# Conditioned block with mLSTM, gated convolution branch and convolutional feed-forward network

A Trainium2 kernel in Tile, and a series of changes to it. Each change is traced through the code, then its result is given.

The kernel runs 640 tokens of width 1024 through an mLSTM branch, a convolution branch and a gated feed-forward network, with conditioned normalisation between them. Products with the streamed weights run on TensorE into PSUM as three passes over high and low parts of each operand, and 18 of the 22 blocks of the feed-forward down projection use seven-product block forms. Weights arrive by DMA in `st` tiles and are split by ScalarE and VectorE into `wh` and `wl` tiles, while most activations live in the 38 slots of tag `A`. Side work is held in generators and background lanes, which `_Order` resumes between matmuls from a model of engine times. This fixes the order in which instructions are written; semaphores between engines are generated.

## The inputs

The reference program's inputs, by name, type and shape:

~~~text
x_prompt: float32 [1, 128, 1024]
x_sample: float32 [1, 512, 1024]
c: float32 [1, 1024]
state_C: float32 [1, 1, 2, 4, 128, 128]
state_n: float32 [1, 1, 2, 4, 128]
state_m: float32 [1, 1, 2, 4]
c_ctx: float32 [1024]
w_ada: float32 [1, 1024, 6144]
b_ada: float32 [1, 6144]
norm1_g: float32 [1, 1024]
w_in: float32 [1, 1024, 5136]
b_in: float32 [1, 5136]
mlstm_norm_g: float32 [1, 512]
w_proj_a: float32 [1, 512, 1024]
conv_dw_w: float32 [1, 31, 512]
conv_dw_b: float32 [1, 512]
conv_ln_g: float32 [1, 512]
conv_ln_b: float32 [1, 512]
w_proj_b: float32 [1, 512, 1024]
w_out: float32 [1, 1024, 1024]
norm2_g: float32 [1, 1024]
w_up: float32 [1, 1024, 5632]
ffn_dw_w: float32 [1, 3, 3, 2816]
ffn_dw_b: float32 [1, 2816]
w_down: float32 [1, 2816, 1024]
final_norm_g: float32 [1024]
~~~

## The kernel

This version passes the check below. Parts that the changes do not touch are left out, as marked.

~~~python
from contextlib import ExitStack
import numpy as np
import concourse.bass as bass
import concourse.tile as tile
from concourse import mybir
from concourse._compat import with_exitstack
F32 = mybir.dt.float32
F32R = mybir.dt.float32r
BF16 = mybir.dt.bfloat16
AF = mybir.ActivationFunctionType
ALU = mybir.AluOpType
P = 128
D = 1024
KD = D // P
NCTX = 128
NLAT = 512
T = NCTX + NLAT
TH = T // 2
NH = 4
NCH = T // P
CONV_W = 31
PADW = 15
TF = 656
D_FF = 2816
NF = D_FF // P
NFH = NF // 2
GRID_W = 64
ROWP = GRID_W + 1
NROW = NLAT // GRID_W
GF = NCTX + 1 + NROW * ROWP
EPS = 1e-6
QS = float(P) ** -0.5
BIG = 1e30
_COLS = {}
_n = 0
for _name, _w in [("c", 16), ("b_ada", 48), ("norm1_g", 8), ("b_q", 4), ("b_k", 4), ("b_o", 4), ("b_gi", 1),
                  ("b_gf", 1), ("b_ua", 4), ("b_ub", 4), ("b_ga", 8), ("b_gb", 8), ("mlstm_g", 4),
                  ("conv_b", 4), ("ln_g", 4), ("ln_b", 4), ("conv_w", 4 * CONV_W), ("norm2_g", 8),
                  ("ffn_b", NF), ("ffn_w", NF * 9), ("final_g", 8), ("m0", 1)]:
    _COLS[_name] = (_n, _n + _w)
    _n += _w
NCOLS = _n
NSEL = 128 + 128 + 4 + 8 + 8
NMASK = 2 * 128
ROUNDS = [list(range(6 * r, 6 * r + 6)) for r in range(3)]
LASTF = list(range(18, NF))
UPS = [list(range(0, 7)), list(range(7, 13)), list(range(13, 19)), list(range(19, NF))]
NPR = 3
FORMS = ["A11", "S1", "S2", "A12", "S3", "S4", "A22"]
READS = [("S1", "S3", "A22"), ("A11", "S2", "A12", "S3", "S4")]
FW_ = NPR * P
NA = 38
NA2 = 21
NAD = 4
HOLE = 600.0
NB = 15
NC2 = 11
SLACK = 450.0
ROOM = 400.0
COLD = 0.0
TL = 384
SLACK_FFN = -1000.0
MARGIN = 0.0
NFST = 256
NAD1 = 6
NST = 3
NWT = 3
FIRST = [("u", 0), ("u", 4), ("g", 0), ("k", 0)]
ORDER = [("u", 0), ("g", 0), ("k", 0), ("q", 0), ("k", 1), ("q", 1), ("u", 1), ("v", 0), ("u", 2), ("u", 3),
         ("k", 2), ("q", 2), ("k", 3), ("q", 3), ("v", 1), ("o", 0), ("o", 1), ("o", 2), ("o", 3)]
BRANCH = [(w[0], int(w[1])) for w in
# ... lines 72 to 115 left out
GB = 8
BLOCKS, HELD, PAIRS = _blocks()
NSTART = 2
NGRP = -(-len(BLOCKS) // GB)
UNITS = []
# ... lines 121 to 125 left out
UNIT_AT = {_u: _i for _i, _u in enumerate(UNITS)}
class _Timed:
    def __init__(self, eng, order, key):
        self._eng, self._order, self._key = eng, order, key
    def __getattr__(self, name):
        fn = getattr(self._eng, name)
        def call(*args, **kw):
            ops = [a for a in (*args, *kw.values()) if hasattr(a, "tensor")]
            if self._key == "V":
                self._order.before(ops)
            self._order.issue(self._key, name, ops, args, kw)
            return fn(*args, **kw)
        return call
class _Order:
    LAT = 150.0
    SETS = {AF.Sqrt: 0, AF.Exp: 1, AF.Tanh: 1, AF.Ln: 2, AF.Gelu_apprx_tanh: 3}
# ... lines 142 to 155 left out
    def now(self):
        return self.free.get("PE", 0.0)
    @staticmethod
    def _size(ap):
        n = 1
        for d in ap.shape[1:]:
            n *= d
        return n
    def cost(self, key, name, ops, args, kw):
        n = self._size(ops[0])
        if key == "PE":
# ... lines 167 to 187 left out
        return ops[0].shape[0] * n * 4 / 360.0
    def issue(self, key, name, ops, args, kw):
        out, ins = ops[0], ops[1:]
        acc = kw.get("accum_out")
# ... lines 192 to 204 left out
        if self.line is not None and key in ("V", "S", "G"):
            self.line[0] = max(self.line[0], done)
    def ring(self, key, tile_, bufs):
        names = self.rings.setdefault(key, [])
        names.append(tile_.tensor.name)
        if len(names) > bufs:
            self.avail[names[-1]] = self.used.get(names[-1 - bufs], 0.0)
        return tile_
    def force(self, t):
        while not t[2]:
            self._go(t)
    def before(self, ops):
        while self.idle_work() and not self.filling:
            t = max(self.ready.get(a.tensor.name, 0.0) for a in ops[1:] or ops)
            if t < self.free.get("V", 0.0) + HOLE:
                break
            self.fill()
    def spawn(self, gen):
        t = [0.0, gen, False]
        self.side.append(t)
        self._go(t)
        return t
    def _go(self, t):
        outer, self.line = self.line, t
        t[0] = self.now
        try:
            wait = next(t[1])
            t[0] = max(t[0] if wait is None else wait, self.now + 50.0)
        except StopIteration:
            t[2] = True
            self.side.remove(t)
        self.line = outer
    def until(self, *tiles):
        while True:
            t = max(self.ready.get(a.tensor.name, 0.0) for a in tiles) + MARGIN
            if t <= self.now:
                return
            yield t
    def room(self, key):
        while self.free.get(key, 0.0) > self.now + ROOM:
            yield self.free[key] - ROOM
    def step(self):
        for t in list(self.side):
            if not t[2] and t[0] <= self.now:
                self._go(t)
        while self.idle_work() and self.free.get("V", 0.0) < self.now + (SLACK if min(self.bg) < 20 else self.slack):
            self.fill()
    def finish_one(self):
        first = min((s for s in self.side if s is not self.line), key=lambda s: s[0])
        self.free["PE"] = max(self.now, first[0])
        self._go(first)
        self.step()
    def finish(self, *tasks):
        for t in tasks:
            while not t[2]:
                self.finish_one()
    def idle_work(self):
        return any(lane < 20 or not self.hold for lane in self.bg)
    def later(self, tag, fn, lane=0):
        self.bg.setdefault(lane, []).append((tag, fn))
    def fill(self):
        outer, self.line = self.line, None
        self.filling = True
        lane = min(self.bg, key=lambda k: k // 10)
        work = self.bg.pop(lane)
        work.pop(0)[1]()
        if work:
            self.bg[lane] = work
        self.line = outer
        self.filling = False
    def waits(self, tag):
        return any(t == tag for work in self.bg.values() for t, _ in work)
    def need(self, tag):
        while self.waits(tag):
            self.fill()
@with_exitstack
# ... lines 281 to 296 left out
):
    nc = tc.nc
    od = _Order()
    V, S, G, PE, Q = (_Timed(e, od, k) for e, k in ((nc.vector, "V"), (nc.scalar, "S"), (nc.gpsimd, "G"),
                                                    (nc.tensor, "PE"), (nc.sync, "Q")))
    cp = ctx.enter_context(tc.tile_pool(name="cp", bufs=1))
    ap = ctx.enter_context(tc.tile_pool(name="ap", bufs=NA))
    sp = ctx.enter_context(tc.tile_pool(name="sp", bufs=NST))
    wp = ctx.enter_context(tc.tile_pool(name="wp", bufs=NWT))
    sm = ctx.enter_context(tc.tile_pool(name="sm", bufs=2))
    pools = {}
    def psum_pools(nmm, nps):
        if pools:
            pools["stack"].close()
        pools["stack"] = st = ExitStack()
        pools["nmm"], pools["nps"] = nmm, nps
        od.rings.clear()
        pools["mm"] = st.enter_context(tc.tile_pool(name=f"mm{nmm}", bufs=nmm, space=bass.MemoryType.PSUM))
        pools["ps"] = st.enter_context(tc.tile_pool(name=f"ps{nps}", bufs=nps, space=bass.MemoryType.PSUM))
    psum_pools(2, 4)
    ctx.enter_context(tc.manual_schedule())
    first = ExitStack()
    adp = first.enter_context(tc.tile_pool(name="adp", bufs=2 * NAD1))
    def A(shape, dt=F32, name="a"):
        return ap.tile(shape, dt, tag="A", name=name)
    def small(shape, name):
        if shape[1] >= 64:
            return A(shape, name=name)
        return sm.tile(shape, F32, tag=name, name=name)
    def mm_ps():
        return od.ring("mm", pools["mm"].tile([P, 2, 512], F32, tag="mm", name="mm"), pools["nmm"])
    def ps():
        return od.ring("ps", pools["ps"].tile([P, 512], F32, tag="ps", name="ps"), pools["nps"])
    def halves(t):
        return t[:, 0:T].rearrange("p (h n) -> p h n", h=2)
    HALF = [slice(0, TH), slice(TH, T)]
    cols = cp.tile([P, NCOLS], F32, name="cols")
    sel = cp.tile([P, NSEL], F32, name="sel")
    ident = sel[:, 0:128]
    adasel = sel[:, 128:256]
    sel8 = sel[:, 260:268]
    def col(name, i=0):
        a = _COLS[name][0] + i
        return cols[:, a:a + 1]
    def colr(name):
        a, b = _COLS[name]
        return cols[:, a:b]
    bidx = {b: i for i, b in enumerate(BLOCKS)}
    stage = {}
    ready = {}
    lines = {}
    live = {}
    raws = {}
    def load(g, must=True):
        if g in stage or g in ready or g in raws or g >= NGRP:
            return
        while len(live) >= NST:
            if not must:
                return
            od.force(next(t for t in lines.values() if not t[2]))
        t = od.ring("st", sp.tile([P, GB * P], F32, tag="st", name="wst"), NST)
        n = 2 * FW_ if g in PAIRS or g - 1 in PAIRS else GB * P
        Q.dma_start(t[:, 0:n], w_d[g, :, 0:n])
        stage[g] = t
        live[g] = 1 if n == GB * P else len(READS[g not in PAIRS])
    def prep(g):
        if g in ready or g >= NGRP:
            return
        load(g)
        src = stage.pop(g)
        hi = od.ring("wh", wp.tile([P, GB * P], F32R, tag="wh", name="wh"), NWT)
        lo = od.ring("wl", wp.tile([P, GB * P], F32R, tag="wl", name="wl"), NWT)
        def parts():
            yield from od.until(src)
            S.activation(hi, src, AF.Copy)
            yield
            V.tensor_sub(lo, src, hi.bitcast(F32))
            live.pop(g)
        ready[g] = (hi, lo)
        lines[g] = od.spawn(parts())
    sums_, form_at = {}, {}
    def prep_form(g, j):
        u = ("f", g, j)
        if u in form_at:
            return
        for gg in (g, g + 1):
            if gg not in raws:
                load(gg)
                raws[gg] = stage.pop(gg)
        t2, t1 = raws[g], raws[g + 1]
        a21, a22, a11, a12 = t2[:, 0:FW_], t2[:, FW_:2 * FW_], t1[:, 0:FW_], t1[:, FW_:2 * FW_]
        tag = ("wh", "wl")[UNIT_AT[u] % 2]
        w = od.ring(tag, wp.tile([P, GB * P], F32R, tag=tag, name=tag), NWT)
        hi, lo = w[:, 0:FW_], w[:, 512:512 + FW_]
        nm = FORMS[j]
        def parts():
            yield from od.until(t1, t2)
            if nm[0] == "A":
                src = {"A11": a11, "A12": a12, "A22": a22}[nm]
            else:
                while nm in ("S2", "S4") and (g, {"S2": "S1", "S4": "S2"}[nm]) not in sums_:
                    yield
                src = sums_[g, nm] = A([P, FW_], name="sf")
                if nm == "S1":
                    V.tensor_add(src, a21, a22)
                else:
                    x, y = {"S2": (sums_.get((g, "S1")), a11), "S3": (a11, a21), "S4": (a12, sums_.get((g, "S2")))}[nm]
                    V.tensor_sub(src, x, y)
                if nm in ("S2", "S4"):
                    sums_.pop((g, {"S2": "S1", "S4": "S2"}[nm]))
                if nm in ("S3", "S4"):
                    sums_.pop((g, nm))
                yield
            S.activation(hi, src, AF.Copy)
            yield
            V.tensor_sub(lo, src, hi.bitcast(F32))
            for gg in (g, g + 1):
                if nm in READS[gg - g]:
                    live[gg] -= 1
                    if not live[gg]:
                        live.pop(gg)
        if nm == "A22":
            raws.pop(g), raws.pop(g + 1)
        form_at[u] = (hi, lo)
        lines[u] = od.spawn(parts())
    def ahead(i):
        room = 2 * NWT
        while i < len(UNITS):
            kind, g, j = UNITS[i]
            room -= 2 if kind == "c" else 1
# ... lines 427 to 434 left out
        while i < len(UNITS) and n < NST - 1:
            kind, g, j = UNITS[i]
            for gg in (g,) if kind == "c" else (g, g + 1):
                if n < NST - 1 and gg not in raws:
                    load(gg, False)
                    n += 1
            i += 1 if kind == "c" else len(FORMS) - j
    def form(g, j):
        u = ("f", g, j)
        ahead(UNIT_AT[u])
        od.force(lines.pop(u))
        return form_at[u]
    state = {"g": -1}
    def W(b, width=P):
        g, o = divmod(bidx[b], GB)
        if g > state["g"]:
            state["g"] = g
            held = HELD.get(g)
            if g < NSTART or held is not None:
                for gg in range(g, g + NWT if held is None else held):
                    prep(gg)
                if g >= NSTART:
                    for gg in range(g + NWT, g + NWT + NST - 1):
                        load(gg)
            else:
                ahead(UNIT_AT["c", g, 0])
        if g in lines:
            od.force(lines.pop(g))
        hi, lo = ready[g]
        return hi[:, o * P:o * P + width], lo[:, o * P:o * P + width]
    def three(out, whl, xhl, first, last, shared=0, again=False):
        (wh, wl), (xh, xl) = whl, xhl
        for i, (o, s) in enumerate(out):
            PE.matmul(o, lhsT=wh, rhs=xh[:, s], start=first and (i, shared) != (0, 2), stop=False,
                      skip_group_check=again)
        od.step()
        for o, s in out:
            PE.matmul(o, lhsT=wh, rhs=xl[:, s], start=False, stop=False, skip_group_check=again)
        od.step()
        for i, (o, s) in enumerate(out):
            PE.matmul(o, lhsT=wl, rhs=xh[:, s], start=False, stop=last and (i, shared) != (0, 1),
                      skip_group_check=again)
        od.step()
    def mtile(mat, m, ks, xs, pt=None, first=True, last=True):
        pt = mm_ps() if pt is None else pt
        outs = [(pt[:, h, 0:TH], HALF[h]) for h in range(2)]
        for i, k in enumerate(ks):
            three(outs, W((mat, k, m)), xs[i], first and i == 0, last and i == len(ks) - 1)
        return pt
    def views(pt, t, rows=slice(0, P)):
        if isinstance(pt, list):
            return [(a[rows], t[:, s]) for a, s in pt]
        return [(pt[rows, :, 0:TH], halves(t))]
    def split(src, name, hi=None, lo=None):
        hi = A([P, T], F32R, name + "h") if hi is None else hi
        lo = A([P, T], F32R, name + "l") if lo is None else lo
        S.activation(hi, src, AF.Copy)
        V.tensor_sub(lo, src, hi.bitcast(F32))
        return hi, lo
    ones32 = cp.tile([P, 32], F32, name="ones32")
    V.memset(ones32, 1.0)
    epsc = cp.tile([P, 1], F32, name="epsc")
    V.memset(epsc, EPS)
    bgrp = T // 4
    def colsum_into(pc, tile_, n, first, last):
        for g in range(4):
            PE.matmul(pc[32 * g:32 * g + 32, 0:n], lhsT=ones32, rhs=tile_[:, g * n:(g + 1) * n],
                      start=first, stop=last, tile_position=(0, 32 * g))
    def bcast(r, n):
        out = []
        for h in range(2):
            pt = ps()
            for j in range(2):
                g = 2 * h + j
                PE.matmul(pt[:, j * n:(j + 1) * n], lhsT=sel[:, 256 + g:257 + g].to_broadcast([P, P]), rhs=r,
                          start=True, stop=True)
            out.append(pt[:, 0:2 * n])
        return out
    def rstd(src, w, scale, name):
        y = small([P, w], name + "y")
        S.activation(y, src, AF.Sqrt, scale=scale, bias=epsc)
        v = small([P, w], name + "v")
        V.tensor_scalar(v, src, scale, EPS, op0=ALU.mult, op1=ALU.add)
        V.reciprocal(y, y)
        t = small([P, w], name + "t")
        V.tensor_mul(t, y, y)
        V.scalar_tensor_tensor(t, t, -0.5, v, op0=ALU.mult, op1=ALU.mult)
        V.scalar_tensor_tensor(y, t, 1.5, y, op0=ALU.add, op1=ALU.mult)
        return y
    def sqrt_table():
        t = small([P, 1], "warm")
        S.activation(t, epsc, AF.Sqrt)
# ... lines 527 to 535 left out
    def ada1_load(j):
        t = [adp.tile([P, 4, 256], F32, tag="ad1", name="adst") for _ in range(2)]
        for i in range(2):
            Q.dma_start(t[i], ada1_d[j, :, 4 * i:4 * i + 4, :])
        adst[j] = t
# ... lines 541 to 557 left out
    sc_pad = cp.tile([P, KD, 32], F32, name="sc_pad")
    V.memset(sc_pad, 0.0)
    V.tensor_scalar(sc_pad[:, :, 0:2], th.rearrange("p (k c) -> p k c", c=2), 0.5, None, op0=ALU.mult)
    mods = cp.tile([P, 48, 2], F32, name="mods")
    sc1p = cp.tile([P, 8], F32, name="sc1p")
    V.tensor_scalar(sc1p, colr("b_ada")[:, 8:16], 1.0, None, op0=ALU.add)
    halfc = cp.tile([P, 40], F32, name="halfc")
    HC = {}
# ... lines 566 to 571 left out
    r1 = rstd(pc[:, 0:bgrp], bgrp, 1.0 / D, "rs")
    def hcol(name, i):
        return halfc[:, HC[name] + i:HC[name] + i + 1]
    a1 = cp.tile([P, 8, 2], F32, name="a1")
# ... lines 576 to 640 left out
    def tile_of(nm, m):
        return pu[FIRST.index((nm, m))] if (nm, m) in FIRST else mtile(nm, m, range(KD), hs)
    def glu(m):
# ... lines 644 to 653 left out
        G.memset(g[:, T + PADW:TF], 0.0)
        od.spawn(glu_out(m, t, y, g))
    def glu_out(m, t, y, g):
        yield from od.until(t)
        V.scalar_tensor_tensor(g[:, 0:NCTX], t[:, 0:NCTX], 1.0, y[:, 0:NCTX], op0=ALU.add, op1=ALU.mult)
        V.scalar_tensor_tensor(g[:, NCTX + PADW:T + PADW], t[:, NCTX:T], 1.0, y[:, NCTX:T],
                               op0=ALU.add, op1=ALU.mult)
        add_conv(m, g)
    z = [None] * 4
    MID = CONV_W // 2
    def conv_tap(m, g, j):
        d = j - MID
        w = col("conv_w", m * CONV_W + j)
        if d == 0:
            z[m] = A([P, TF], name="z")
            V.tensor_scalar(z[m], g, w, col("conv_b", m), op0=ALU.mult, op1=ALU.add)
        else:
            a, b = max(0, -d), TF - max(0, d)
            V.scalar_tensor_tensor(z[m][:, a:b], g[:, a + d:b + d], w, z[m][:, a:b],
                                   op0=ALU.mult, op1=ALU.add)
    def add_conv(m, g):
        for j in [MID] + [j for j in range(CONV_W) if j != MID]:
            od.later("conv", lambda m=m, g=g, j=j: conv_tap(m, g, j), 10 + m % 2)
        conv_in.append(m)
    conv_in = []
    modp = cp.tile([P, 32, 2, 2], F32, name="modp")
    cb = []
    def ada_cond():
        for c in range(2):
            for i in range(2):
                t = A2([P, 512], name="cb")
                Q.dma_start(t, crow_d[c:c + 1, 512 * i:512 * i + 512].to_broadcast([P, 512]))
                e = A2([P, 512], name="cbt")
                S.activation(e, t, AF.Tanh, scale=0.5)
                cb.append(t)
                od.later("cond", lambda t=t, e=e: V.scalar_tensor_tensor(t, e, 1.0, t, op0=ALU.add, op1=ALU.mult), 20)
    adq = {}
    def ada_load(n):
        if n < 64:
            t, i = divmod(n, 2)
            st = adp2.tile([P, 512], F32, tag="ad", name="ad")
            Q.dma_start(st, ada2_d[t, :, 512 * i:512 * i + 512])
            adq[n] = st
    def ada_tile(n, c):
        t, i = divmod(n, 2)
        if n not in adq:
            ada_load(n)
        st = adq[n]
        junk = sm.tile([P, 512], BF16, tag="junk", name="junk", bufs=2)
        V.scalar_tensor_tensor(junk, st, 0.5, cb[2 * c + i], op0=ALU.mult, op1=ALU.mult,
                               accum_out=modp[:, t, i, c:c + 1])
        if c == 1:
            adq.pop(n)
            ada_load(n + NAD)
    def ada_done(a, b):
        V.tensor_add(mods[:, 16 + a:16 + b, :], modp[:, a:b, 0, :], modp[:, a:b, 1, :])
        V.tensor_add(mods[:, 16 + a:16 + b, :], mods[:, 16 + a:16 + b, :],
                     colr("b_ada")[:, 16 + a:16 + b].unsqueeze(2).to_broadcast([P, b - a, 2]))
    mid = ExitStack()
    mc = mid.enter_context(tc.tile_pool(name="mc", bufs=1))
    bp = mid.enter_context(tc.tile_pool(name="bp", bufs=NB))
    cp2 = mid.enter_context(tc.tile_pool(name="cp2", bufs=NC2))
    vp = mid.enter_context(tc.tile_pool(name="vp", bufs=2 * NCH))
    P1 = P + 1
    def B(shape, name):
        return bp.tile(shape, F32, tag="B", name=name)
    def C2(shape, name):
        return cp2.tile(shape, F32, tag="C", name=name)
    kT = {}
    qT = {}
    bqs = cp.tile([P, 4], F32, name="bqs")
    V.tensor_scalar(bqs, colr("b_q"), QS, None, op0=ALU.mult)
    def kq_tile(nm, m):
        pt = tile_of(nm, m)
        t = A([P, T], name=nm)
        for src, dst in views(pt, t):
            if nm == "k":
                S.activation(dst, src, AF.Identity, bias=col("b_k", m))
            else:
                S.activation(dst, src, AF.Identity, scale=QS, bias=bqs[:, m:m + 1])
        (kT if nm == "k" else qT)[m] = t
# ... lines 735 to 737 left out
    for p in range(2):
        for c in range(NCH):
            t = vp.tile([P, 2, P1], F32, tag="v", name="va")
# ... lines 741 to 743 left out
    def v_tile(p):
        for c in range(NCH):
            o = mm_ps()[:, 0, 0:256]
            tok = slice(c * P, (c + 1) * P)
            for k in range(KD):
                three([(o, slice(0, 256))], (hs[k][0][:, tok], hs[k][1][:, tok]), W(("v", k, 2 * p), 256),
                      k == 0, k == KD - 1)
            V.tensor_tensor(va[p, c][:, :, 0:P], o.rearrange("p (a b) -> p a b", a=2),
                            vb[:, 256 * p:256 * p + 256].rearrange("p (a b) -> p a b", a=2), op=ALU.add)
        vdone.append(p)
    GR = 64
    FW, BW = slice(0, 4), slice(32, 36)
    ca = mc.tile([P, NCH, P], F32, name="ca")
    ej = mc.tile([P, NCH, GR], F32, name="ej")
    decb = mc.tile([P, 8, NCH], F32, name="decb")
    ones64 = mc.tile([GR, P], F32, name="ones64")
    V.memset(ones64, 1.0)
    MR = A([P, T], F32R, name="MR")
    IR = A([P, T], F32R, name="IR")
    def gates(pg):
# ... lines 764 to 783 left out
        M = A([GR, T], name="M")
# ... lines 785 to 852 left out
    Ca = mc.tile([P, 8, P + 1], F32, name="Ca")
# ... lines 854 to 856 left out
    maskb = mc.tile([P, 2, 4, P], BF16, name="maskb")
    for d in range(2):
        V.tensor_copy(maskb[:, d], mk0[:, d * P:(d + 1) * P].unsqueeze(1).to_broadcast([P, 4, P]))
    identb = mc.tile([P, P], BF16, name="identb")
    V.tensor_copy(identb, ident)
    selM = mc.tile([P, 8], F32R, name="selM")
# ... lines 863 to 866 left out
    PR = {}
# ... lines 868 to 911 left out
    def scan(p, d):
        kq, E, qp = PR[p]
        hd = (2 * p, 2 * p + 1)
        order = list(range(NCH)) if d == 0 else [0] + list(range(NCH - 1, 0, -1))
        row = 32 * d
        def pre(c, last):
            V.tensor_mul(E[c][:, d], kq[c][:, 1], E[c][:, d])
            if last:
                return None
            kw = C2([P, 2, P], "kw")
            for i, h in enumerate(hd):
                V.tensor_scalar(kw[:, i, :], kq[c][:, 0, i, :], ca[:, c, GR + row + h:GR + row + h + 1], None,
                                op0=ALU.mult)
            return kw
        kw = pre(order[0], False)
        for n, c in enumerate(order):
            last = n == NCH - 1
            yield
            yield from od.until(E[c], va[p, c], Ca, *([] if last else [kw]))
            if not last:
                pk = ps()
                for i, h in enumerate(hd):
                    PE.matmul(pk[:, i * P1:(i + 1) * P1], lhsT=kw[:, i, :], rhs=va[p, c][:, i, :], start=True,
                              stop=True)
            pn = ps()
            for i, h in enumerate(hd):
# ... lines 938 to 949 left out
            rd = sm.tile([P, 2], F32, tag="rd", name="rd", bufs=4)
# ... lines 951 to 968 left out
    def square(p, c):
        yield from od.until(hf_[p, c])
        sq = C2([P, 2, P], "hsq")
        for i in range(2):
            S.activation(sq[:, i, :], hf_[p, c][:, i, :], AF.Square, accum_out=sa_[p][:, c, i:i + 1])
# ... lines 974 to 1021 left out
    def conv_norm():
        while len(conv_in) < 4 or od.waits("conv"):
            yield
        yield from od.until(*z)
# ... lines 1026 to 1048 left out
        for m in range(4):
            yield from od.room("V")
            ts_.append(od.spawn(conv_out(m, rb)))
            yield
        while not all(t[2] for t in ts_):
            yield
    def conv_out(m, rb):
        for h in range(2):
            s = slice(2 * nz * h, 2 * nz * (h + 1))
            V.tensor_mul(z[m][:, s], z[m][:, s], rb[h])
        yield
        V.tensor_scalar(z[m], z[m], hcol("ln_g", m), hcol("ln_b", m), op0=ALU.mult, op1=ALU.add)
        yield
        t = A([P, TF], name="zt")
        S.activation(t, z[m], AF.Tanh)
        yield
        y = A([P, T], name="zy")
        V.scalar_tensor_tensor(y[:, 0:NCTX], t[:, 0:NCTX], 1.0, z[m][:, 0:NCTX], op0=ALU.add, op1=ALU.mult)
        V.scalar_tensor_tensor(y[:, NCTX:T], t[:, NCTX + PADW:T + PADW], 1.0, z[m][:, NCTX + PADW:T + PADW],
                               op0=ALU.add, op1=ALU.mult)
        hi, lo = zs[m] = A([P, T], F32R, "zh"), A([P, T], F32R, "zl")
        yield
        S.activation(hi, y, AF.Copy)
        yield
        V.tensor_sub(lo, y, hi.bitcast(F32))
    sgt = {}
    def gate_tile(nm, m):
        pt = mtile(nm, m, range(KD), hs)
        t = A2([P, T], name=nm) if m in (2, 3) else A([P, T], name=nm)
        S.activation(halves(t), pt[:, :, 0:TH], AF.Tanh, scale=0.5, bias=hcol("b_" + nm, m))
        sgt[nm, m] = t
    def o_tile(m):
        pt = mtile("o", m, range(KD), hs)
        t = A([P, T], name="sgo")
        S.activation(halves(t), pt[:, :, 0:TH], AF.Tanh, scale=0.5, bias=hcol("b_o", m))
        V.tensor_scalar(t, t, 1.0, hcol("mlstm_g", m), op0=ALU.add, op1=ALU.mult)
        sgo[m] = t
    t_gates = t_ml = None
    for nm, m in ORDER:
        if nm == "g":
            t_gates = od.spawn(gates(tile_of("g", 0)))
            t_ml = od.spawn(mlstm())
            t_cn = od.spawn(conv_norm())
        elif nm == "u":
            glu(m)
# ... lines 1094 to 1101 left out
    def A2(shape, dt=F32, name="b"):
        return ap2.tile(shape, dt, tag="B", name=name)
    def close_mid():
# ... lines 1105 to 1108 left out
        ap2 = ctx.enter_context(tc.tile_pool(name="ap2", bufs=NA2))
        adp2 = ctx.enter_context(tc.tile_pool(name="adp2", bufs=NAD))
# ... lines 1111 to 1120 left out
    def project(m, nm, src):
        pt = mtile(nm, m, range(4), src)
        t = sgt["ga" if nm == "pa" else "gb", m]
        V.scalar_tensor_tensor(halves(t), halves(t), 1.0, pt[:, :, 0:TH], op0=ALU.add, op1=ALU.mult)
    for nm, m in BRANCH:
        if nm == "g":
            gate_tile("ga", m)
            gate_tile("gb", m)
        elif nm == "a":
            if m == 0:
                close_mid()
            project(m, "pa", hA)
        else:
            if m == 0:
                od.finish(t_cn)
                psum_pools(3, 2)
            project(m, "pb", zs)
            a, b = sgt.pop(("ga", m)), sgt.pop(("gb", m))
            V.tensor_add(a, a, b)
            mg.append(split(a, "mg", A2([P, T], F32R, "mgh"), A2([P, T], F32R, "mgl")))
    def pieces(s):
        return [(c, max(a, s.start), min(b, s.stop)) for c, a, b in ((0, 0, NCTX), (1, NCTX, T))
                if max(a, s.start) < min(b, s.stop)]
    def mhalf(mat, m, ks, xs, s, pt=None, first=True, last=True):
        pt = mm_ps()[:, 0, 0:s.stop - s.start] if pt is None else pt
        for i, k in enumerate(ks):
            three([(pt, s)], W((mat, k, m)), xs[i], first and i == 0, last and i == len(ks) - 1)
        return pt
    def residual(xj, pt, gate, s):
        for c, a, b in pieces(s):
            V.scalar_tensor_tensor(xj[:, a:b], pt[:, a - s.start:b - s.start], gate[:, c:c + 1], xj[:, a:b],
                                   op0=ALU.mult, op1=ALU.add)
    x2 = []
    for m in range(8):
        t = A([P, T], name="x2")
        Q.dma_start(t, xT[m])
        x2.append(t)
    def square_sum(m, s, sums, name):
        sq = A([P, s.stop - s.start], name=name)
        S.activation(sq, x2[m][:, s], AF.Square)
        if m in (0, KD - 1):
            sums.append(sq)
            return
        yield from od.until(sq)
        V.tensor_add(sums[0], sums[0], sq)
    def sums_in(sums, adds, n):
        while not all(t[2] for t in adds):
            yield
        pc = ps()
        for i in range(2):
            yield from od.until(sums[i])
            colsum_into(pc, sums[i], n, i == 0, i == 1)
        return pc[:, 0:n]
    def bcast_part(r):
        pt = ps()
        n = r.shape[1]
        for g in range(4):
            PE.matmul(pt[:, g * n:(g + 1) * n], lhsT=sel[:, 256 + g:257 + g].to_broadcast([P, P]), rhs=r,
                      start=True, stop=True)
        return pt[:, 0:4 * n]
    a2 = cp.tile([P, 8, 2], F32, name="a2")
    h2 = []
    def norm2(h, sums, adds):
        pc = yield from sums_in(sums, adds, TH // 4)
        if h == 0:
# ... lines 1186 to 1217 left out
    g1h = cp.tile([P, 8, 2], F32, name="g1h")
# ... lines 1219 to 1237 left out
    g2c = mods[:, 40:48, :]
    def lat_rows(t):
        return t[:, NCTX + 1:GF].rearrange("p (r w) -> p r w", w=ROWP)
    acts = {}
    def ffn_tap(f, g, acc, i):
        L0 = NCTX + 1
        dh, dw = TAPS[i]
        off = dh * ROWP + dw
        if dh == 0:
            a, b = max(0, -dw), GF - max(0, dw)
        else:
            a, b = max(L0, L0 - dh * ROWP), min(GF, GF - dh * ROWP)
            b = min(b, GF - off)
        V.scalar_tensor_tensor(acc[:, a:b], g[:, a + off:b + off], col("ffn_w", 9 * f + 4 + 3 * dh + dw),
                               acc[:, a:b], op0=ALU.mult, op1=ALU.add)
    TAPS = [(0, 0)] + [(dh, dw) for dh in (0, -1, 1) for dw in (-1, 0, 1) if dh or dw]
    accs = {}
    t_act = {}
    def ffn_gate(f, pgt):
        od.need(("ffn", f - 2))
        g = gb_[f % 2]
        S.activation(g[:, 0:NCTX], pgt[:, 0, 0:NCTX], AF.Copy)
        S.activation(lat_rows(g)[:, 0:3, 0:GRID_W], pgt[:, 0, NCTX:TH].rearrange("p (r w) -> p r w", w=GRID_W), AF.Copy)
        S.activation(lat_rows(g)[:, 3:8, 0:GRID_W], pgt[:, 1, 0:TH].rearrange("p (r w) -> p r w", w=GRID_W), AF.Copy)
        accs[f] = acc = A([P, TF], name="acc")
        S.activation(acc[:, 0:GF], g[:, 0:GF], AF.Identity, scale=col("ffn_w", 9 * f + 4), bias=col("ffn_b", f))
        for i in range(1, 9):
            od.later(("ffn", f), lambda i=i: ffn_tap(f, g, acc, i), f % 2)
    def ffn_out(f, pvt):
        while od.waits(("ffn", f)):
            yield
        acc = accs.pop(f)
        yield from od.until(acc)
        ge = A([P, T], name="ge")
        S.activation(ge[:, 0:NCTX], acc[:, 0:NCTX], AF.Gelu_apprx_tanh)
        S.activation(ge[:, NCTX:T].rearrange("p (r w) -> p r w", w=GRID_W), lat_rows(acc)[:, :, 0:GRID_W],
                     AF.Gelu_apprx_tanh)
        yield
        V.tensor_mul(halves(ge), halves(ge), pvt[:, :, 0:TH])
        if f in LASTF:
            hi, lo = A2([P, T], F32R, "ah"), A2([P, T], F32R, "al")
            yield
            S.activation(hi, ge, AF.Copy)
            yield
            V.tensor_sub(lo, ge, hi.bitcast(F32))
            acts[f] = (hi, lo)
            return
        yield
        yield from pair_forms(f, ge)
    xf, ges, xlive = {}, {}, [0]
    def x_form(p, nm, src):
        if xlive[0] < (NA2 if g2_in else NA2 - 4):
            t = A2([P, 2, TH], F32R, "xf")
            xlive[0] += 1
            xa2.append(p // 3)
        else:
            t = A([P, 2, TH], F32R, "xf")
        S.activation(t[:, 0, :], src, AF.Copy)
        yield
        V.tensor_sub(t[:, 1, :], src, t[:, 0, :].bitcast(F32))
        xf[p, nm] = (t[:, 0, :], t[:, 1, :])
    xa2, g2_in = [], []
    def pair_forms(f, ge):
        p = f // 2
        b1, b2 = ge[:, HALF[0]], ge[:, HALF[1]]
# ... lines 1303 to 1316 left out
        for nm, src in (("T2", t[:, 1, :]), ("B21", b1), ("T3", u[:, 0, :]), ("B22", b2), ("T4", u[:, 1, :])):
            yield from x_form(p, nm, src)
    def ffn_act(f, pvt):
        t_act[f] = od.spawn(ffn_out(f, pvt))
    def ffn_tile(f):
        ffn_gate(f, mtile("up", f, range(KD), h2))
        if f - 2 in t_act:
            od.finish(t_act[f - 2])
        ffn_act(f, mtile("up", NF + f, range(KD), h2))
    def act(f):
        od.finish(t_act[f])
        return acts[f]
    def dn(fn, mat, m, fs, *args, **kw):
        pt = kw.pop("pt", None)
        first, last = kw.pop("first", True), kw.pop("last", True)
        for i, f in enumerate(fs):
            pt = fn(mat, m, [f], [act(f)], *args, pt=pt, first=first and i == 0, last=last and i == len(fs) - 1)
        return pt
    od.slack = SLACK_FFN
    first3 = [0, NF, 1]
    pts = [mm_ps() for _ in first3]
    for h in range(2):
        mat, rng = ("upA", "upB")[h], HALF[h]
        for j in range(KD):
            while (h, j) not in h2_in:
                od.finish_one()
            for pt, m in zip(pts[:2], first3):
                mhalf(mat, m, [j], [h2[j]], rng, pt=pt[:, h, 0:TH], first=j == 0, last=j == KD - 1)
        if h == 1:
            ffn_gate(0, pts[0])
            ffn_act(0, pts[1])
        mhalf(mat, 1, range(KD), h2, rng, pt=pts[2][:, h, 0:TH])
    ffn_gate(1, pts[2])
    ffn_act(1, mtile("up", NF + 1, range(KD), h2))
    dn_groups = {v: g for g, v in PAIRS.items()}
    def dn_round(r):
        fs = ROUNDS[r]
        for f in fs:
            od.finish(t_act[f])
        if r == 0:
            od.need("g2")
            g2_in.append(True)
        shared = None
        for q in range(4):
            g, m1, m2 = dn_groups[r, q], 2 * q, 2 * q + 1
            ab = mm_ps()
            if q % 2 == 0:
                shared = mm_ps()
            pa, pb, pd = ab[:, 0, 0:TH], ab[:, 1, 0:TH], shared[:, q % 2, 0:TH]
            for pt, wn, xn, opens, outs in (
                    (pa, "A11", "B11", True, [(m1, 0)]),
                    (pb, "S1", "T1", True, [(m2, 1)]),
                    (pa, "S2", "T2", False, [(m1, 1)]),
                    (pd, "A12", "B21", True, [(m1, 0)]),
                    (pa, "S3", "T3", False, [(m2, 1)]),
                    (pb, "S4", "B22", False, [(m1, 1)]),
                    (pa, "A22", "T4", False, [(m2, 0)])):
                hi, lo = form(g, FORMS.index(wn))
                for i in range(NPR):
                    o = slice(i * P, (i + 1) * P)
                    three([(pt, slice(0, TH))], (hi[:, o], lo[:, o]), xf[fs[2 * i] // 2, xn],
                          opens and i == 0, i == NPR - 1, again=not opens)
                form_at.pop(("f", g, FORMS.index(wn)))
                for m, h in outs:
                    residual(x2[m], pt, g2c[:, m, :], HALF[h])
        for k in [k for k in xf if k[0] // 3 == r]:
            xf.pop(k)
        n = xa2.count(r)
        xlive[0] -= n
        xa2[:] = [v for v in xa2 if v != r]
    for i, fs in enumerate(UPS):
        for f in fs[2:] if i == 0 else fs:
            ffn_tile(f)
        if i < len(ROUNDS):
            dn_round(i)
    ks = LASTF
    PARTS = [slice(0, TL), slice(TL, T)]
    def final(h, sums, adds):
        s = PARTS[h]
        n = (s.stop - s.start) // 4
        pc = yield from sums_in(sums, adds, n)
        r3 = rstd(pc, n, 1.0 / D, "rs")
        yield
        yield from od.until(r3)
        rb = bcast_part(r3)
        if h == 0:
            for j in range(KD):
                V.scalar_tensor_tensor(x2[j][:, s], x2[j][:, s], col("final_g", j), rb, op0=ALU.mult, op1=ALU.mult)
                Q.dma_start(yT[j, :, s], x2[j][:, s])
                yield
            return
        for j in range(0, KD, 2):
            t = A([P, 2, 4 * n], name="yo")
            for i in range(2):
                V.scalar_tensor_tensor(t[:, i, :], x2[j + i][:, s], col("final_g", j + i), rb,
                                       op0=ALU.mult, op1=ALU.mult)
            Q.dma_start(yT[j:j + 2, :, s].rearrange("j p n -> p j n"), t)
    t_f = []
    for h in range(2):
        mat, s = ("dnA", "dnB")[h], PARTS[h]
        sums, adds = [], []
        npre = 3 if h == 0 else 0
        pts = [dn(mhalf, mat, m, ks[:-1], s, last=False) for m in range(npre)]
        for m in range(8):
            if m < npre:
                pt = dn(mhalf, mat, m, ks[-1:], s, pt=pts[m], first=False)
            else:
                pt = dn(mhalf, mat, m, ks, s)
            residual(x2[m], pt, g2c[:, m, :], s)
            adds.append(od.spawn(square_sum(m, s, sums, "sq3")))
        t_f.append(od.spawn(final(h, sums, adds)))
    od.finish(*t_f)
    pools["stack"].close()
def _columns(v):
    v = np.asarray(v)
    r = v.reshape(-1, v.shape[-1] // P, P)
    return np.transpose(r, (2, 0, 1)).reshape(P, -1)
def _layout(inputs):
# ... lines 1435 to 1448 left out
    def put(name, v):
        s = _COLS[name]
        cols[:, s[0]:s[1]] = v
# ... lines 1452 to 1514 left out
    C = f["state_C"][0, 0].reshape(8, P, P)
# ... lines 1516 to 1518 left out
_INS = ["xT", "cols", "crow", "sel", "mask", "vbias", "ada1", "ada2", "w", "cst"]
_OUTS = [("yT", (KD, P, T)), ("ocst", (P, 8, P + 1)), ("om", (64, 1))]
def kernel(**inputs):
# ... lines 1522 to 1526 left out
    for name in _INS:
        a = np.ascontiguousarray(lay[name])
        arrays[f"in_{name}"] = a
        args.append(nc.dram_tensor(f"in_{name}", a.shape, mybir.dt.from_np(a.dtype), kind="ExternalInput").ap())
    for name, shape in _OUTS:
        args.append(nc.dram_tensor(f"out_{name}", shape, F32, kind="ExternalOutput").ap())
# ... lines 1533 to 1546 left out
~~~

## The check

Each version is built for the chip and then run in the instruction-level simulator with its race detector on. The run must end, and the outputs must be finite and agree with the reference within bounds. A version can fail by a data race (a PSUM bank conflict among them), a semaphore race, a deadlock, NaN or inf, wrong values, a read of memory that it has not written, or a refusal by the build. The simulator fills memory that was never written with NaN and refuses most reads of bytes that still belong to an earlier tile. Tile gives a tile its slot at its first write; tiles of one tag take their slots in the order in which the code first writes them, while other ready work may be reordered; a deadlock over slots is found when the kernel is built.

## Change 1, to the kernel above

~~~diff
--- before.py
+++ after.py
@@ -47,7 +47,6 @@
 UPS = [list(range(0, 7)), list(range(7, 13)), list(range(13, 19)), list(range(19, NF))]
 NPR = 3
 FORMS = ["A11", "S1", "S2", "A12", "S3", "S4", "A22"]
-READS = [("S1", "S3", "A22"), ("A11", "S2", "A12", "S3", "S4")]
 FW_ = NPR * P
 NA = 38
 NA2 = 21
@@ -345,20 +344,13 @@
     stage = {}
     ready = {}
     lines = {}
-    live = {}
-    raws = {}
-    def load(g, must=True):
-        if g in stage or g in ready or g in raws or g >= NGRP:
+    def load(g):
+        if g in stage or g in ready or g >= NGRP:
             return
-        while len(live) >= NST:
-            if not must:
-                return
-            od.force(next(t for t in lines.values() if not t[2]))
         t = od.ring("st", sp.tile([P, GB * P], F32, tag="st", name="wst"), NST)
         n = 2 * FW_ if g in PAIRS or g - 1 in PAIRS else GB * P
         Q.dma_start(t[:, 0:n], w_d[g, :, 0:n])
         stage[g] = t
-        live[g] = 1 if n == GB * P else len(READS[g not in PAIRS])
     def prep(g):
         if g in ready or g >= NGRP:
             return
@@ -371,10 +363,9 @@
             S.activation(hi, src, AF.Copy)
             yield
             V.tensor_sub(lo, src, hi.bitcast(F32))
-            live.pop(g)
         ready[g] = (hi, lo)
         lines[g] = od.spawn(parts())
-    sums_, form_at = {}, {}
+    raws, sums_, form_at = {}, {}, {}
     def prep_form(g, j):
         u = ("f", g, j)
         if u in form_at:
@@ -410,11 +401,6 @@
             S.activation(hi, src, AF.Copy)
             yield
             V.tensor_sub(lo, src, hi.bitcast(F32))
-            for gg in (g, g + 1):
-                if nm in READS[gg - g]:
-                    live[gg] -= 1
-                    if not live[gg]:
-                        live.pop(gg)
         if nm == "A22":
             raws.pop(g), raws.pop(g + 1)
         form_at[u] = (hi, lo)
@@ -436,7 +422,7 @@
             kind, g, j = UNITS[i]
             for gg in (g,) if kind == "c" else (g, g + 1):
                 if n < NST - 1 and gg not in raws:
-                    load(gg, False)
+                    load(gg)
                     n += 1
             i += 1 if kind == "c" else len(FORMS) - j
     def form(g, j):
@@ -462,18 +448,16 @@
             od.force(lines.pop(g))
         hi, lo = ready[g]
         return hi[:, o * P:o * P + width], lo[:, o * P:o * P + width]
-    def three(out, whl, xhl, first, last, shared=0, again=False):
+    def three(out, whl, xhl, first, last, shared=0):
         (wh, wl), (xh, xl) = whl, xhl
         for i, (o, s) in enumerate(out):
-            PE.matmul(o, lhsT=wh, rhs=xh[:, s], start=first and (i, shared) != (0, 2), stop=False,
-                      skip_group_check=again)
+            PE.matmul(o, lhsT=wh, rhs=xh[:, s], start=first and (i, shared) != (0, 2), stop=False)
         od.step()
         for o, s in out:
-            PE.matmul(o, lhsT=wh, rhs=xl[:, s], start=False, stop=False, skip_group_check=again)
+            PE.matmul(o, lhsT=wh, rhs=xl[:, s], start=False, stop=False)
         od.step()
         for i, (o, s) in enumerate(out):
-            PE.matmul(o, lhsT=wl, rhs=xh[:, s], start=False, stop=last and (i, shared) != (0, 1),
-                      skip_group_check=again)
+            PE.matmul(o, lhsT=wl, rhs=xh[:, s], start=False, stop=last and (i, shared) != (0, 1))
         od.step()
     def mtile(mat, m, ks, xs, pt=None, first=True, last=True):
         pt = mm_ps() if pt is None else pt
@@ -1375,7 +1359,7 @@
                 for i in range(NPR):
                     o = slice(i * P, (i + 1) * P)
                     three([(pt, slice(0, TH))], (hi[:, o], lo[:, o]), xf[fs[2 * i] // 2, xn],
-                          opens and i == 0, i == NPR - 1, again=not opens)
+                          opens and i == 0, i == NPR - 1)
                 form_at.pop(("f", g, FORMS.index(wn)))
                 for m, h in outs:
                     residual(x2[m], pt, g2c[:, m, :], HALF[h])
@@ -1411,7 +1395,6 @@
                 V.scalar_tensor_tensor(t[:, i, :], x2[j + i][:, s], col("final_g", j + i), rb,
                                        op0=ALU.mult, op1=ALU.mult)
             Q.dma_start(yT[j:j + 2, :, s].rearrange("j p n -> p j n"), t)
-    t_f = []
     for h in range(2):
         mat, s = ("dnA", "dnB")[h], PARTS[h]
         sums, adds = [], []
@@ -1424,8 +1407,8 @@
                 pt = dn(mhalf, mat, m, ks, s)
             residual(x2[m], pt, g2c[:, m, :], s)
             adds.append(od.spawn(square_sum(m, s, sums, "sq3")))
-        t_f.append(od.spawn(final(h, sums, adds)))
-    od.finish(*t_f)
+        t_f = od.spawn(final(h, sums, adds))
+    od.finish(t_f)
     pools["stack"].close()
 def _columns(v):
     v = np.asarray(v)
~~~

The change removes the `live`/`READS` accounting from `load`, drops `skip_group_check` from `three`, and finishes only the last `final` task. Two things are to be checked: whether every reader of the `st` tile that a new `load` displaces is issued before that load, and whether the `start=False` matmuls that resume `pa` and `pb` after a `stop=True` are accepted and accumulate as intended.

Tag `st` has `NST` = 3 slots. A pair holds two raw tiles: `t2` is read up to `A22`, `t1` up to `S4`. `ahead` starts with `room = 2 * NWT` = 6, and a `"c"` unit takes 2. A lookahead from either of the last two `"c"` units before a pair therefore spawns at most four forms, `A11` to `A12`. Its second loop finds both `gg` in `raws`, jumps `len(FORMS) - j` units to the next pair of `dn_round`, and calls `load` twice.

The first DMA takes the third slot and the second needs a fourth. `t2` waits for `A22`, `t1` for `S4`, and the new tile for its own forms. Later `ahead` calls write all those reads, after the waiting DMA. The DMA waits for reads written after it; under `tc.manual_schedule()` it holds every later DMA of `nc.sync` behind it, and the reads likely stand behind work that needs one.

`A11` closes `pa` with `stop=True` and `S2` resumes with `start=False`. The Trainium skill's PSUM page gives `last_mm` no effect, so a chip would add. Without `skip_group_check` a group check may refuse the resumed group, a possible second fault. A deadlock over slots is found when the kernel is built, so the slot wait is met before that matmul or the single-task `od.finish(t_f)` matters.

Verdict: it deadlocks.

Result: the version deadlocked.

~~~text
DeadlockException: Deadlock detected!
Tile wst_6462 (needed by I-6463, InstDMACopy from kernel.py::136) is waiting for a slot of tag 'st' of pool 'sp' (bufs=3); all of that tag's slots are held by wst_6319, wst_6390, wst_6460.
If the tiles on a line above must be live at the same time, raise bufs= for their tag or give some of them another tag.
  line 1516, in kernel: with tile.TileContext(nc) as tc:
~~~

## Change 2, to the kernel above

This one passes the check and is taken as given; a later change starts from it.

~~~diff
--- before.py
+++ after.py
@@ -1081,7 +1081,7 @@
         pt = mtile("o", m, range(KD), hs)
         t = A([P, T], name="sgo")
         S.activation(halves(t), pt[:, :, 0:TH], AF.Tanh, scale=0.5, bias=hcol("b_o", m))
-        V.tensor_scalar(t, t, 1.0, hcol("mlstm_g", m), op0=ALU.add, op1=ALU.mult)
+        S.activation(t, t, AF.Identity, scale=hcol("mlstm_g", m), bias=hcol("mlstm_g", m))
         sgo[m] = t
     t_gates = t_ml = None
     for nm, m in ORDER:
@@ -1121,7 +1121,8 @@
     def project(m, nm, src):
         pt = mtile(nm, m, range(4), src)
         t = sgt["ga" if nm == "pa" else "gb", m]
-        V.scalar_tensor_tensor(halves(t), halves(t), 1.0, pt[:, :, 0:TH], op0=ALU.add, op1=ALU.mult)
+        for src, dst in views(pt, t):
+            V.scalar_tensor_tensor(dst, dst, 1.0, src, op0=ALU.add, op1=ALU.mult)
     for nm, m in BRANCH:
         if nm == "g":
             gate_tile("ga", m)
~~~

## Change 3, on top of change 2

~~~diff
--- before.py
+++ after.py
@@ -305,15 +305,15 @@
     wp = ctx.enter_context(tc.tile_pool(name="wp", bufs=NWT))
     sm = ctx.enter_context(tc.tile_pool(name="sm", bufs=2))
     pools = {}
-    def psum_pools(nmm, nps):
+    def psum_pools(nmm, nps, banks):
         if pools:
             pools["stack"].close()
         pools["stack"] = st = ExitStack()
-        pools["nmm"], pools["nps"] = nmm, nps
+        pools["nmm"], pools["nps"], pools["banks"] = nmm, nps, banks
         od.rings.clear()
         pools["mm"] = st.enter_context(tc.tile_pool(name=f"mm{nmm}", bufs=nmm, space=bass.MemoryType.PSUM))
         pools["ps"] = st.enter_context(tc.tile_pool(name=f"ps{nps}", bufs=nps, space=bass.MemoryType.PSUM))
-    psum_pools(2, 4)
+    psum_pools(2, 4, 2)
     ctx.enter_context(tc.manual_schedule())
     first = ExitStack()
     adp = first.enter_context(tc.tile_pool(name="adp", bufs=2 * NAD1))
@@ -324,7 +324,13 @@
             return A(shape, name=name)
         return sm.tile(shape, F32, tag=name, name=name)
     def mm_ps():
+        if pools["banks"] == 1:
+            return mm_bank(), mm_bank()
         return od.ring("mm", pools["mm"].tile([P, 2, 512], F32, tag="mm", name="mm"), pools["nmm"])
+    def mm_bank():
+        return od.ring("mm", pools["mm"].tile([P, 512], F32, tag="mm", name="mm"), pools["nmm"])
+    def bank(pt, h):
+        return pt[h][:, 0:TH] if isinstance(pt, tuple) else pt[:, h, 0:TH]
     def ps():
         return od.ring("ps", pools["ps"].tile([P, 512], F32, tag="ps", name="ps"), pools["nps"])
     def halves(t):
@@ -477,13 +483,15 @@
         od.step()
     def mtile(mat, m, ks, xs, pt=None, first=True, last=True):
         pt = mm_ps() if pt is None else pt
-        outs = [(pt[:, h, 0:TH], HALF[h]) for h in range(2)]
+        outs = [(bank(pt, h), HALF[h]) for h in range(2)]
         for i, k in enumerate(ks):
             three(outs, W((mat, k, m)), xs[i], first and i == 0, last and i == len(ks) - 1)
         return pt
     def views(pt, t, rows=slice(0, P)):
         if isinstance(pt, list):
             return [(a[rows], t[:, s]) for a, s in pt]
+        if isinstance(pt, tuple):
+            return [(bank(pt, h)[rows], t[:, HALF[h]]) for h in range(2)]
         return [(pt[rows, :, 0:TH], halves(t))]
     def split(src, name, hi=None, lo=None):
         hi = A([P, T], F32R, name + "h") if hi is None else hi
@@ -1057,7 +1065,7 @@
             s = slice(2 * nz * h, 2 * nz * (h + 1))
             V.tensor_mul(z[m][:, s], z[m][:, s], rb[h])
         yield
-        V.tensor_scalar(z[m], z[m], hcol("ln_g", m), hcol("ln_b", m), op0=ALU.mult, op1=ALU.add)
+        S.activation(z[m], z[m], AF.Identity, scale=hcol("ln_g", m), bias=hcol("ln_b", m))
         yield
         t = A([P, TF], name="zt")
         S.activation(t, z[m], AF.Tanh)
@@ -1075,7 +1083,8 @@
     def gate_tile(nm, m):
         pt = mtile(nm, m, range(KD), hs)
         t = A2([P, T], name=nm) if m in (2, 3) else A([P, T], name=nm)
-        S.activation(halves(t), pt[:, :, 0:TH], AF.Tanh, scale=0.5, bias=hcol("b_" + nm, m))
+        for src, dst in views(pt, t):
+            S.activation(dst, src, AF.Tanh, scale=0.5, bias=hcol("b_" + nm, m))
         sgt[nm, m] = t
     def o_tile(m):
         pt = mtile("o", m, range(KD), hs)
@@ -1134,7 +1143,7 @@
         else:
             if m == 0:
                 od.finish(t_cn)
-                psum_pools(3, 2)
+                psum_pools(6, 2, 1)
             project(m, "pb", zs)
             a, b = sgt.pop(("ga", m)), sgt.pop(("gb", m))
             V.tensor_add(a, a, b)
@@ -1143,7 +1152,7 @@
         return [(c, max(a, s.start), min(b, s.stop)) for c, a, b in ((0, 0, NCTX), (1, NCTX, T))
                 if max(a, s.start) < min(b, s.stop)]
     def mhalf(mat, m, ks, xs, s, pt=None, first=True, last=True):
-        pt = mm_ps()[:, 0, 0:s.stop - s.start] if pt is None else pt
+        pt = mm_bank()[:, 0:s.stop - s.start] if pt is None else pt
         for i, k in enumerate(ks):
             three([(pt, s)], W((mat, k, m)), xs[i], first and i == 0, last and i == len(ks) - 1)
         return pt
@@ -1257,9 +1266,9 @@
     def ffn_gate(f, pgt):
         od.need(("ffn", f - 2))
         g = gb_[f % 2]
-        S.activation(g[:, 0:NCTX], pgt[:, 0, 0:NCTX], AF.Copy)
-        S.activation(lat_rows(g)[:, 0:3, 0:GRID_W], pgt[:, 0, NCTX:TH].rearrange("p (r w) -> p r w", w=GRID_W), AF.Copy)
-        S.activation(lat_rows(g)[:, 3:8, 0:GRID_W], pgt[:, 1, 0:TH].rearrange("p (r w) -> p r w", w=GRID_W), AF.Copy)
+        S.activation(g[:, 0:NCTX], bank(pgt, 0)[:, 0:NCTX], AF.Copy)
+        S.activation(lat_rows(g)[:, 0:3, 0:GRID_W], bank(pgt, 0)[:, NCTX:TH].rearrange("p (r w) -> p r w", w=GRID_W), AF.Copy)
+        S.activation(lat_rows(g)[:, 3:8, 0:GRID_W], bank(pgt, 1).rearrange("p (r w) -> p r w", w=GRID_W), AF.Copy)
         accs[f] = acc = A([P, TF], name="acc")
         S.activation(acc[:, 0:GF], g[:, 0:GF], AF.Identity, scale=col("ffn_w", 9 * f + 4), bias=col("ffn_b", f))
         for i in range(1, 9):
@@ -1274,7 +1283,8 @@
         S.activation(ge[:, NCTX:T].rearrange("p (r w) -> p r w", w=GRID_W), lat_rows(acc)[:, :, 0:GRID_W],
                      AF.Gelu_apprx_tanh)
         yield
-        V.tensor_mul(halves(ge), halves(ge), pvt[:, :, 0:TH])
+        for src, dst in views(pvt, ge):
+            V.tensor_mul(dst, dst, src)
         if f in LASTF:
             hi, lo = A2([P, T], F32R, "ah"), A2([P, T], F32R, "al")
             yield
@@ -1342,11 +1352,11 @@
             while (h, j) not in h2_in:
                 od.finish_one()
             for pt, m in zip(pts[:2], first3):
-                mhalf(mat, m, [j], [h2[j]], rng, pt=pt[:, h, 0:TH], first=j == 0, last=j == KD - 1)
+                mhalf(mat, m, [j], [h2[j]], rng, pt=bank(pt, h), first=j == 0, last=j == KD - 1)
         if h == 1:
             ffn_gate(0, pts[0])
             ffn_act(0, pts[1])
-        mhalf(mat, 1, range(KD), h2, rng, pt=pts[2][:, h, 0:TH])
+        mhalf(mat, 1, range(KD), h2, rng, pt=bank(pts[2], h))
     ffn_gate(1, pts[2])
     ffn_act(1, mtile("up", NF + 1, range(KD), h2))
     dn_groups = {v: g for g, v in PAIRS.items()}
@@ -1357,13 +1367,9 @@
         if r == 0:
             od.need("g2")
             g2_in.append(True)
-        shared = None
         for q in range(4):
             g, m1, m2 = dn_groups[r, q], 2 * q, 2 * q + 1
-            ab = mm_ps()
-            if q % 2 == 0:
-                shared = mm_ps()
-            pa, pb, pd = ab[:, 0, 0:TH], ab[:, 1, 0:TH], shared[:, q % 2, 0:TH]
+            pa, pb, pd = (mm_bank()[:, 0:TH] for _ in range(3))
             for pt, wn, xn, opens, outs in (
                     (pa, "A11", "B11", True, [(m1, 0)]),
                     (pb, "S1", "T1", True, [(m2, 1)]),
~~~

The change switches the last PSUM phase to six one-bank `mm` tiles, reached through `bank` and `views`, and moves the `ln_g`/`ln_b` step to ScalarE. Two things are to be checked: whether every user of `mm_ps` after `psum_pools(6, 2, 1)` handles a tuple, and whether each displaced `mm` bank, including those of `pvt`, has its last reader issued before its slot is needed.

After `psum_pools(6, 2, 1)`, `mm_ps` returns two `mm_bank()` tiles, and 6 + 2 fill the eight banks. `mtile`, `ffn_gate` and the `first3` loop go through `bank`; `project`, `gate_tile` and `ffn_out` go through `views`, which pairs bank `h` with `t[:, HALF[h]]`, 320 columns each. `v_tile` and `o_tile` index a three-dimensional tile, but they run in the `ORDER` loop before the switch. `mhalf` and `dn_round` take single banks.

The three copies out of `pgt` are issued inside `ffn_gate`. A `pvt` waits for its task, so a gate request meets at most two old `pvt` and itself: six banks. `od.finish(t_act[f - 2])` then stands before the next `pvt`, which meets one old `pvt`: four, as the copies out of `pgt` are issued. `dn_round` finishes its six `f`, leaving one `pvt` beside `pa`, `pb` and `pd`: five, with each `residual` written directly after its form. In the last part the first bank joins at most two `pvt`, and `act(20)` ends before the second, so five suffice.

The `ln_g`/`ln_b` step computes scale times `z[m]` plus bias in place over the same columns.

Verdict: it passes the check.

Result: the version passed the check.

## Change 4, to the kernel above

~~~diff
--- before.py
+++ after.py
@@ -47,7 +47,6 @@
 UPS = [list(range(0, 7)), list(range(7, 13)), list(range(13, 19)), list(range(19, NF))]
 NPR = 3
 FORMS = ["A11", "S1", "S2", "A12", "S3", "S4", "A22"]
-READS = [("S1", "S3", "A22"), ("A11", "S2", "A12", "S3", "S4")]
 FW_ = NPR * P
 NA = 38
 NA2 = 21
@@ -345,20 +344,13 @@
     stage = {}
     ready = {}
     lines = {}
-    live = {}
-    raws = {}
-    def load(g, must=True):
-        if g in stage or g in ready or g in raws or g >= NGRP:
+    def load(g):
+        if g in stage or g in ready or g >= NGRP:
             return
-        while len(live) >= NST:
-            if not must:
-                return
-            od.force(next(t for t in lines.values() if not t[2]))
         t = od.ring("st", sp.tile([P, GB * P], F32, tag="st", name="wst"), NST)
         n = 2 * FW_ if g in PAIRS or g - 1 in PAIRS else GB * P
         Q.dma_start(t[:, 0:n], w_d[g, :, 0:n])
         stage[g] = t
-        live[g] = 1 if n == GB * P else len(READS[g not in PAIRS])
     def prep(g):
         if g in ready or g >= NGRP:
             return
@@ -371,10 +363,9 @@
             S.activation(hi, src, AF.Copy)
             yield
             V.tensor_sub(lo, src, hi.bitcast(F32))
-            live.pop(g)
         ready[g] = (hi, lo)
         lines[g] = od.spawn(parts())
-    sums_, form_at = {}, {}
+    raws, sums_, form_at = {}, {}, {}
     def prep_form(g, j):
         u = ("f", g, j)
         if u in form_at:
@@ -410,11 +401,6 @@
             S.activation(hi, src, AF.Copy)
             yield
             V.tensor_sub(lo, src, hi.bitcast(F32))
-            for gg in (g, g + 1):
-                if nm in READS[gg - g]:
-                    live[gg] -= 1
-                    if not live[gg]:
-                        live.pop(gg)
         if nm == "A22":
             raws.pop(g), raws.pop(g + 1)
         form_at[u] = (hi, lo)
@@ -436,7 +422,7 @@
             kind, g, j = UNITS[i]
             for gg in (g,) if kind == "c" else (g, g + 1):
                 if n < NST - 1 and gg not in raws:
-                    load(gg, False)
+                    load(gg)
                     n += 1
             i += 1 if kind == "c" else len(FORMS) - j
     def form(g, j):
@@ -1411,7 +1397,6 @@
                 V.scalar_tensor_tensor(t[:, i, :], x2[j + i][:, s], col("final_g", j + i), rb,
                                        op0=ALU.mult, op1=ALU.mult)
             Q.dma_start(yT[j:j + 2, :, s].rearrange("j p n -> p j n"), t)
-    t_f = []
     for h in range(2):
         mat, s = ("dnA", "dnB")[h], PARTS[h]
         sums, adds = [], []
@@ -1424,8 +1409,8 @@
                 pt = dn(mhalf, mat, m, ks, s)
             residual(x2[m], pt, g2c[:, m, :], s)
             adds.append(od.spawn(square_sum(m, s, sums, "sq3")))
-        t_f.append(od.spawn(final(h, sums, adds)))
-    od.finish(*t_f)
+        t_f = od.spawn(final(h, sums, adds))
+    od.finish(t_f)
     pools["stack"].close()
 def _columns(v):
     v = np.asarray(v)
~~~

The change removes the `live`/`READS` accounting that limits `load`, and finishes only the last `final` task, leaving the matmul group flags alone. Two things are to be checked: whether the `final` task for `PARTS[0]` issues all its `yT` stores before the kernel ends, and whether every `prep` or `prep_form` read of a displaced `st` tile is issued before the `load` that takes its slot.

`t_f` is rebound in each pass, so `od.finish(t_f)` waits for the end of the task of `PARTS[1]` alone. The task of `PARTS[0]` yields after each of its eight stores, and no line waits for its end. That may be a fault, but the build stops before it could show.

Pool `sp` gives tag `st` three slots. A pair fills two: `t2`, read by `S1`, `S3` and `A22`, and `t1`, read by `A11`, `S2`, `A12`, `S3` and `S4`. The lookahead budget is `2 * NWT` = 6, and a `"c"` unit costs 2, so starting from one it reaches at most the fourth form, `A12`. Once a form is reached, the load loop sees both groups in `raws`, advances by `len(FORMS) - j` to the following pair of `dn_round`, and its bound `n < NST - 1` admits two calls of `load`.

The first call fills slot three; the second finds none free. `t2` is held for `A22`, `t1` for `S4`, and the newest tile for forms later still. Under `tc.manual_schedule()` the waiting DMA holds every later DMA of `nc.sync` behind it, and those reads, written after it, likely stand behind work that needs one: a closed circle.

Verdict: it deadlocks.

Result: the version deadlocked.

~~~text
DeadlockException: Deadlock detected!
Tile wst_6462 (needed by I-6463, InstDMACopy from kernel.py::136) is waiting for a slot of tag 'st' of pool 'sp' (bufs=3); all of that tag's slots are held by wst_6319, wst_6390, wst_6460.
If the tiles on a line above must be live at the same time, raise bufs= for their tag or give some of them another tag.
  line 1518, in kernel: with tile.TileContext(nc) as tc:
~~~
